# A change to a kernel

A Trainium2 kernel in raw Bass for eight cores. Each change is traced through the code before it is run; then its result is given, and at the end why.

## The inputs

From the reference program:

~~~python
D_MODEL = 2048
BATCH = 1
SEQ = 8192
DEPTH = 1
DEC_BATCH = 128
DEC_SEQ = 8
PAST_LEN = 8192
HEAD_DIM = 64
N_Q_HEADS = 16
N_KV_HEADS = 4
GROUP = N_Q_HEADS // N_KV_HEADS
ATTN_WIDTH = N_Q_HEADS * HEAD_DIM
KV_WIDTH = N_KV_HEADS * HEAD_DIM
WINDOW = 128
BLOCK = 128
CONV_CH = D_MODEL // 2
CONV_WIDTH = 31
D_FF = 256 * (-(-8 * D_MODEL // (3 * 256)))
ROPE_THETA = 10000.0
LN_EPS = 1e-5
ALPHA = (2 * DEPTH) ** 0.25
BETA = (8 * DEPTH) ** -0.25
ATTN_SCALE = HEAD_DIM ** -0.5
NEG = -1e30
N_IN = ATTN_WIDTH + 2 * KV_WIDTH + 2 * CONV_CH + 2 * D_MODEL
SPLITS = tuple(np.cumsum([ATTN_WIDTH, KV_WIDTH, KV_WIDTH, CONV_CH, CONV_CH, D_MODEL]).tolist())
def setup_inputs(seed: int = 0) -> dict:
    key = jax.random.key(seed)
    ks = jax.random.split(key, 26)
    nbuf = min(WINDOW, PAST_LEN)
    f32 = jnp.float32
    def nrm(k, shape, scale):
        return jax.random.normal(k, shape, f32) * scale
    return {
        "x_prompt": nrm(ks[0], (BATCH, SEQ, D_MODEL), 1.0),
        "x_sample": nrm(ks[1], (DEC_BATCH, DEC_SEQ, D_MODEL), 1.0),
        "c_prompt": nrm(ks[2], (BATCH, D_MODEL), 1.0),
        "c_sample": nrm(ks[3], (DEC_BATCH, D_MODEL), 1.0),
        "cache_k_win": nrm(ks[4], (DEPTH, DEC_BATCH, nbuf, N_KV_HEADS, HEAD_DIM), 1.0),
        "cache_v_win": nrm(ks[5], (DEPTH, DEC_BATCH, nbuf, N_KV_HEADS, HEAD_DIM), 1.0),
        "state_conv": nrm(ks[6], (DEPTH, DEC_BATCH, CONV_WIDTH - 1, CONV_CH), 0.5),
        "w_ada": nrm(ks[7], (DEPTH, D_MODEL, 6 * D_MODEL), 0.5 * D_MODEL ** -0.5),
        "b_ada": nrm(ks[8], (DEPTH, 6 * D_MODEL), 0.1),
        "w_in": nrm(ks[9], (DEPTH, D_MODEL, N_IN), D_MODEL ** -0.5),
        "attn_sinks": nrm(ks[10], (DEPTH, N_Q_HEADS), 0.5),
        "w_dw": nrm(ks[11], (DEPTH, CONV_WIDTH, CONV_CH), CONV_WIDTH ** -0.5),
        "b_dw": nrm(ks[12], (DEPTH, CONV_CH), 0.01),
        "cn_gain": 1.0 + nrm(ks[13], (DEPTH, CONV_CH), 0.01),
        "cn_bias": nrm(ks[14], (DEPTH, CONV_CH), 0.01),
        "w_br_attn": nrm(ks[15], (DEPTH, ATTN_WIDTH, D_MODEL), BETA * ATTN_WIDTH ** -0.5),
        "w_br_conv": nrm(ks[16], (DEPTH, CONV_CH, D_MODEL), BETA * CONV_CH ** -0.5),
        "w_out": nrm(ks[17], (DEPTH, D_MODEL, D_MODEL), BETA * D_MODEL ** -0.5),
        "ln1_gain": 1.0 + nrm(ks[18], (DEPTH, D_MODEL), 0.01),
        "ln1_bias": nrm(ks[19], (DEPTH, D_MODEL), 0.01),
        "w_ffn_gate": nrm(ks[20], (DEPTH, D_MODEL, D_FF), D_MODEL ** -0.5),
        "w_ffn_up": nrm(ks[21], (DEPTH, D_MODEL, D_FF), D_MODEL ** -0.5),
        "w_ffn_down": nrm(ks[22], (DEPTH, D_FF, D_MODEL), BETA * D_FF ** -0.5),
        "ln2_gain": 1.0 + nrm(ks[23], (DEPTH, D_MODEL), 0.01),
        "ln2_bias": nrm(ks[24], (DEPTH, D_MODEL), 0.01),
    }
~~~

## The kernel

This version passes the check below. Parts that the changes do not touch are left out, as marked.

~~~python
import numpy as np
from contextlib import ExitStack
import concourse.bass as bass
import concourse.mybir as mybir
from concourse.bass_utils import run_bass_kernel_spmd
F32 = mybir.dt.float32
BF16 = mybir.dt.bfloat16
AF = mybir.ActivationFunctionType
ALU = mybir.AluOpType
AX = mybir.AxisListType
D = 2048
NCORE = 8
# ... lines 13 to 25 left out
def start_order():
    out, t = [], 0
    for k in range(16):
        out.append(("ada", k % 2, k // 2))
        if k in (1, 3, 4, 6, 7, 9, 10):
            out.append(("T", t))
# ... lines 32 to 36 left out
GIDX = {(i, c): k for k, (i, c) in enumerate([x[1:] for x in glu_order() if x[0] == "glu"])}
CORD = (2, 3, 4, 5, 6, 7)
def pieces():
    def rows(v):
        out = []
        for b in range(8):
            out.append(("ada", v, b))
            if b > 2 and b % 2 == 1:
# ... lines 45 to 64 stand in the diff
    for j in range(16):
        out.append(("br", j))
        if j + 3 < 16:
            out.append(("gate", j + 3))
    return out
def ffn_units(th):
    lo, hi = FT[th]
    if th == 1:
# ... lines 73 to 76 left out
def ring_order():
    out = [("ada", v, b) for kind, v, b in [x for x in start_order() if x[0] == "ada"]]
    out += [("glu", i) for i in range(1, 8)] + [("k",), ("v",)] + [("q", i) for i in range(4)]
    for step in [PRE_A, PRE_B] + PIECES:
        out += [p for p in step if p[0] == "ada"]
    for kind, j in gate_order():
        if kind == "gate":
            out.append(("gate", j))
        elif j % 2 == 0:
            out.append(("brw", j // 2))
    out += [("wo", k) for k in (3, 6, 7)]
    for th in range(3):
        out += [("gu", j) for j in range(*FT[th])]
        out += [("dn", th, n, h) for n in range(4) for h in range(2)] if th < 2 else [("dl", k) for k in (1, 2)]
# ... lines 91 to 94 left out
class Flag:
    def __init__(self, sem, at):
        self.sem, self.at, self.n = sem, at, 0
    def up(self, ins, key=None):
        ins.then_inc(self.sem, 1)
        self.n += 1
        if key is not None:
            self.at[key] = self.n
    def note(self, key):
        self.at[key] = self.n
class Landed:
    def __init__(self, sem, at):
        self.sem, self.at, self.n = sem, at, 0
    def up(self, ins, key=None):
        ins.then_inc(self.sem, 16)
        self.n += 16
        if key is not None:
            self.at[key] = self.n
    def note(self, key):
        self.at[key] = self.n
class Lane:
    def __init__(self, e, flag, final):
        self.e, self.flag, self.final, self.seen = e, flag, final, {}
    def wait_ge(self, flag, key):
        value = flag.at[key] if self.final else flag.at.get(key, 0)
        if value > self.seen.get(id(flag), 0):
            self.seen[id(flag)] = value
            self.e.wait_ge(flag.sem, value)
# ... lines 123 to 125 left out
    def go(self, ins, key=None):
        self.flag.up(ins, key)
    def step(self, ins, key=None):
# ... lines 129 to 131 left out
def emit(nc, at, bank, final):
    def din(name, shape):
        return nc.dram_tensor(name, list(shape), F32, kind="ExternalInput").ap()
    def dout(name, shape):
        return nc.dram_tensor(name, list(shape), F32, kind="ExternalOutput").ap()
    def dtmp(name, shape):
        return nc.dram_tensor(name, list(shape), F32, kind="Internal").ap()
# ... lines 139 to 172 left out
    modD = dtmp("modD", [2, 17, D])
    x1D = dtmp("x1D", [9, 128, D])
    with ExitStack() as st:
        def flag(name):
            return Flag(st.enter_context(nc.semaphore(name)), at.setdefault(name, {}))
        def landed(name):
            return Landed(st.enter_context(nc.semaphore(name)), at.setdefault(name, {}))
        def place(name, shape, dt, off):
            return nc.alloc_sbuf_tensor_at(name, list(shape), dt, offset=off)
        pe_done, act_done, dve_done = flag("pe_done"), flag("act_done"), flag("dve_done")
        ring_in = [landed(f"ring{i}_in") for i in range(NRING)]
        wo_in = {k: landed(f"wo{k}_in") for k in (0, 1, 2, 4, 5)}
        dx_in, du_in, dv_in, dw_in = landed("dx_in"), landed("du_in"), landed("dv_in"), landed("dw_in")
        c_in, b_in, g0_in = landed("c_in"), landed("b_in"), landed("g0_in")
# ... lines 187 to 193 stand in the diff
        x1_out = [landed(f"x1_{i}_out") for i in range(3)]
        gs_in, gp_in, lng_in, g2_in, lng2_in = landed("gs_in"), landed("gp_in"), landed("lng_in"), landed("g2_in"), landed("lng2_in")
        xr_in = [landed(f"xr{t}_in") for t in range(9)]
        quad = [st.enter_context(nc.psum_tensor(f"quad{i}", [128, 2048], F32)) for i in range(2)]
        pair = [quad[i // 2][:, (i % 2) * 1024:(i % 2 + 1) * 1024] for i in range(4)]
        ps = [quad[i // 4][:, (i % 4) * 512:(i % 4 + 1) * 512] for i in range(8)]
        M0 = 16512
        TAB = M0 + 12800
        UT = TAB + 3072
# ... lines 203 to 207 left out
        RO = VO + 5248
        DG = RO + 10240
        MO = DG + 7936
        TM = MO + 1280
# ... lines 212 to 214 left out
        def small(name, shape, dt=F32):
            size = int(np.prod(shape[1:])) * (4 if dt == F32 else 2)
            t = place(name, shape, dt, cur[0])
            cur[0] += -(-size // 32) * 32
            assert cur[0] <= TAB
            return t
        identb = small("identb", [128, 128], BF16)
        onesf = small("onesf", [128, 128])
        csT = small("csT", [128, 16, 17], BF16)
        tW2 = place("tW2", [128, 1024], F32, cur[0])
        mod1 = small("mod1", [128, 2, 16, 17])
        mod2 = small("mod2", [128, 2, 16, 17])
        mod3 = small("mod3", [128, 2, 16, 17])
        bT = small("bT", [128, 6, 16])
        identf = small("identf", [128, 128])
        wdwT = small("wdwT", [128, 8, 31])
        cvT = small("cvT", [128, 8, 3])
        sink = small("sink", [128, 5, 4])
        nsink = small("nsink", [128, 5, 4])
        flg = small("flg", [128, 1])
        eps_t = small("eps_t", [128, 1])
        stats = small("stats", [128, 4, 6])
        mv = small("mv", [128, 2])
        rstd0 = small("rstd0", [128, 2])
        nmr0 = small("nmr0", [128, 2])
# ... lines 240 to 246 stand in the diff
        uT = place("uT", [128, 16, 1280], BF16, UT)
        qT = place("qT", [128, 8, 1152], BF16, QO)
        gluT = place("gluT", [128, 8, 1056], BF16, GLU)
        gs = place("gs", [128, 8, 608], BF16, GS)
        kT = place("kT", [128, 2, 1280], BF16, KO)
        vb = place("vb", [128, 10, 4, 65], BF16, VO)
        rcos = place("rcos", [128, 1280], F32, RO)
        rsin = place("rsin", [128, 1280], F32, RO + 5120)
# ... lines 255 to 259 left out
        diag = place("diag", [128, 31, 128], BF16, DG)
# ... lines 261 to 266 left out
        sq = [place(f"sq{i}", [128, 384], F32, TM + 6656 + 1536 * i) for i in range(2)]
# ... lines 268 to 277 left out
        qs = [place("qs0", [128, 16, 32], BF16, TM + 9728), place("qs1", [128, 16, 32], BF16, RO + 9216)]
# ... lines 279 to 305 left out
        def pool_program(e):
            pool = Lane(e, None, final)
            def load(*key):
# ... lines 309 to 313 left out
                if kind == "ada":
                    src = wa[key[1] * 8 + key[2]]
                elif kind == "glu":
                    src = w1[key[1]]
                elif kind == "k":
                    src = w1[8]
                elif kind == "v":
                    src = w1[9]
                elif kind == "q":
                    src = w1[10 + key[1]]
                elif kind == "gate":
                    src = wgt[key[1]]
                elif kind == "brw":
                    src = wbr[key[1]]
                elif kind == "wo":
                    src = wo[key[1]]
                elif kind == "gu":
                    src = w4[key[1]]
                elif kind == "dn":
# ... lines 333 to 337 left out
            for key in ORDER:
# ... lines 339 to 343 left out
                if key == ("ada", 0, 6):
# ... lines 345 to 370 left out
        def sp_program(e):
            sp = Lane(e, None, final)
            c_in.up(e.dma_start(out=craw[:], in_=cT), "all")
            b_in.up(e.dma_start(out=bT[:], in_=badaT.rearrange("p (v c) -> p v c", v=6)), "all")
            for t in range(10):
                if t == 7:
                    sp.wait_ge(pe_done, ("ada", 1, 7))
                if t >= 2:
                    sp.wait_ge(act_done, ("z", t - 2))
                    sp.wait_ge(xs_in[t % 2], t - 2)
# ... lines 381 to 389 left out
            for i8 in range(8):
                sp.wait_ge(dve_done, ("gf", i8))
                gf_out[i8 % 2].up(e.dma_start(out=cnew[i8], in_=gf[i8 % 2][:, 226:384]), i8)
            sp.wait_ge(dve_done, "kf")
            kv_out.up(e.dma_start(out=knew, in_=kf[:]))
            sp.wait_ge(act_done, "vf")
            kv_out.up(e.dma_start(out=vnew, in_=vf[:]), "all")
# ... lines 397 to 404 stand in the diff
            for t in range(8):
                gs_in.up(e.dma_start(out=g1s[t * 16:(t + 1) * 16, :], in_=modD[0, 1:17, :]), "all")
            sp.wait_ge(wo_in[5], "all")
            lng_in.up(e.dma_start(out=gain1[:], in_=lngb[0:1, :].broadcast_to([128, D])), "gain")
            sp.wait_ge(pe_done, ("br", 15))
            gp_in.up(e.dma_start(out=g1p[:], in_=modD[0, 0:1, :].broadcast_to([128, D])), "all")
            xres_in[1].up(e.dma_start(out=XS[1][:], in_=xin[TILES[1] + 1]), 1)
            sp.wait_ge(lng_in, "gain")
            lng_in.up(e.dma_start(out=bias1[:], in_=lngb[1:2, :].broadcast_to([128, D])), "all")
            xres_in[2].up(e.dma_start(out=XS[2][:], in_=xin[TILES[2] + 1]), 2)
            for p in range(9):
                sp.wait_ge(dve_done, ("x1", p))
                x1_out[p % 3].up(e.dma_start(out=x1D[TILES[p]], in_=XS[p % 3][:]), p)
                if p + 3 < 9:
                    sp.wait_ge(act_done, ("z1", p))
                    sp.wait_ge(x1_out[p % 3], p)
                    xres_in[p % 3].up(e.dma_start(out=XS[p % 3][:], in_=xin[TILES[p + 3] + 1]), p + 3)
            sp.wait_ge(act_done, ("z1", 8))
            sp.wait_ge(pe_done, ("T1", 8))
            for k in range(3):
                sp.wait_ge(x1_out[k], 6 + k)
            sp.wait_ge(pe_done, ("gu", 4))
            g2_in.up(e.dma_start(out=g2p[:], in_=modD[1, 0:1, :].broadcast_to([128, D])))
            for t in range(8):
                g2_in.up(e.dma_start(out=g2s[t * 16:(t + 1) * 16, :], in_=modD[1, 1:17, :]), "all")
            for t in range(9):
                sp.wait_ge(pe_done, ("gu", 5 + t))
                xr_in[t].up(e.dma_start(out=XR[:, t, :], in_=x1D[t]), "all")
            sp.wait_ge(pe_done, ("gu", 20))
# ... lines 434 to 436 left out
            sp.wait_ge(pe_done, ("gu", 43))
            sp.wait_ge(dw_in, "all")
            lng2_in.up(e.dma_start(out=gain2[:], in_=lngb[2:3, :].broadcast_to([128, D])), "gain")
            sp.wait_ge(lng2_in, "gain")
            lng2_in.up(e.dma_start(out=bias2[:], in_=lngb[3:4, :].broadcast_to([128, D])), "all")
            for t in range(9):
                for c in range(2 if t == 8 else 1):
                    cs = slice(c * 1024, c * 1024 + 1024) if t == 8 else slice(0, D)
                    sp.wait_ge(dve_done, ("y", t, c))
                    y_out.up(e.dma_start(out=y_main[t, :, cs], in_=XR[:, t, cs]), "all")
            sp.wait_ge(y_out, "all")
            sp.wait_ge(copy_out, "all")
            sp.wait_ge(kv_out, "all")
            sp.wait_ge(gf_out[0], 6)
            sp.wait_ge(gf_out[1], 7)
        def pe_program(e):
            pe = Lane(e, pe_done, final)
            cursor, holder = {}, {}
            def take(u, among=ALL):
# ... lines 456 to 458 left out
                if b in holder:
                    for reader in (act_done, dve_done):
                        if ("free", holder[b]) in reader.at:
                            pe.wait_ge(reader, ("free", holder[b]))
# ... lines 463 to 465 left out
            def take2(u):
                cursor[ALL] = -(-cursor.get(ALL, 0) // 2) * 2
                b = take(u)
                take(u)
                bank[u] = b
                return b
# ... lines 472 to 482 left out
            def ada_cols(v, b, among):
                r = slot("ada", v, b)[:].rearrange("p (k c) -> p k c", c=256)
                u = ("ada", v, b)
# ... lines 486 to 490 left out
                release("ada", v, b)
            def gate_row(v, q, among):
                u = ("row", v, q)
                p = ps[take(u, among)]
                for b in (2 * q, 2 * q + 1):
                    pe.wait_ge(dve_done, ("free", ("ada", v, b)))
# ... lines 497 to 526 left out
            for item in start_order():
                if item[0] == "ada":
# ... lines 529 to 553 left out
            for kind, *a in glu_order():
                if kind == "T":
                    turn_x(a[0], ALL)
                elif tuple(a) not in ((0, 0), (0, 1)):
# ... lines 558 to 571 left out
            def scores(n):
                kind, b, i = ATT[n]
                p = [ps[take(("S", n, h), (0, 1, 2, 3))] for h in range(4)]
                if kind == "p":
                    for h in range(4):
                        e.matmul(p[h][:, 0:256], lhsT=identb[:], rhs=mk[:, 1 if b == 0 else 0, :], start=True, stop=False)
                    for ab in range(2):
                        for h in range(4):
                            row = slice(32 * h, 32 * h + 32)
                            ins = e.matmul(p[h][:, 0:256], lhsT=qT[row, 2 * i + ab, b * 128:(b + 1) * 128],
                                           rhs=kT[row, ab, b * 128:b * 128 + 256], start=False, stop=(ab == 1))
                else:
# ... lines 584 to 586 left out
                    for h in range(4):
                        s = 4 * b + h
                        for ab in range(2):
                            for g in range(4):
                                row = slice(32 * g, 32 * g + 32)
                                e.matmul(p[h][row, 0:128], lhsT=qs[ab][row, s, :], rhs=kcT[row, ab, s, :], start=False, stop=(ab == 1), skip_group_check=True)
                                ins = e.matmul(p[h][row, 128:256], lhsT=qs[ab][row, s, :], rhs=kT[row, ab, 1152:1280], start=False, stop=(ab == 1),
# ... lines 594 to 603 left out
            def values(n):
# ... lines 605 to 607 left out
                pe.wait_ge(act_done, ("free", ("PT", n)))
                for h in range(4):
# ... lines 610 to 613 left out
                    else:
                        s = 4 * b + h
                        for g in range(4):
                            row = slice(32 * g, 32 * g + 32)
                            e.matmul(p[row, h * 65:(h + 1) * 65], lhsT=PT[:, h, 0, row], rhs=vcb[:, s, g, :], start=True, stop=False)
                            ins = e.matmul(p[row, h * 65:(h + 1) * 65], lhsT=PT[:, h, 1, row], rhs=vb[:, 9, g, :], start=False, stop=True)
# ... lines 620 to 627 left out
                else:
                    for h in range(4):
                        for half in range(2):
                            ins = e.transpose(out=pv[half * 64:(half + 1) * 64, h * 128:(h + 1) * 128], in_=Ob[:, h * 64:(h + 1) * 64], identity=identb[:])
                pe_done.up(ins, u)
            def conv(i8, c, h):
                u = ("conv", i8, c)
                if h == 0:
# ... lines 636 to 645 stand in the diff
                        ins = e.matmul(p[:, 256:384], lhsT=diag[:, w, :], rhs=gs[:, i8, w * 16:w * 16 + 128], start=False, stop=(w == 30),
                                       skip_group_check=True)
                pe_done.up(ins, (*u, h))
            for v, b in [a[1:] for a in PRE_A]:
                ada_cols(v, b, (4, 5))
            pe.wait_ge(rope_in, "all")
            pe.wait_ge(mask_in, "all")
# ... lines 653 to 677 stand in the diff
            turn_o(NU - 1)
            for kind, j in gate_order():
                if kind == "gate":
                    r = slot("gate", j)[:].rearrange("p (k c) -> p k c", c=256)
                    for w in range(2):
                        for c, (lo, hi) in enumerate(CH):
                            u = ("gate", j, w, c)
                            group(ps[take(u)][:, 0:384], [(r[:, kc, w * 128:(w + 1) * 128], uT[:, kc, lo:hi]) for kc in range(16)], u)
                    release("gate", j)
                    pe_done.note(("gate", j))
                    if j == 0:
                        pe.wait_ge(dve_done, "sums")
# ... lines 690 to 694 left out
                else:
                    r = slot("brw", j // 2)[:].rearrange("p (j k c) -> p j k c", j=2, c=128)
                    pe.wait_ge(dve_done, ("free", ("OT", NU - 1)))
# ... lines 698 to 708 left out
            for p, t in enumerate(TILES):
                for n2 in range(2):
                    u = ("wo", p, n2)
                    b0 = take2(u)
                    pe.wait_ge(dve_done, ("merged", 15, 2 if t >= 6 else (1 if t >= 3 else 0)))
                    for n in (2 * n2, 2 * n2 + 1):
# ... lines 715 to 723 left out
                    if n2 == 0 and p >= 2:
# ... lines 725 to 727 left out
            for th in range(3):
                lo, hi = FT[th]
                for item in ffn_units(th):
                    if item in ("T7", "T8"):
                        turn_x1(int(item[1]))
                        continue
# ... lines 734 to 744 left out
                if th < 2:
                    for n in range(4):
                        ra, rb = slot("dn", th, n, 0), slot("dn", th, n, 1)
                        for t in range(9):
                            u = ("dn", th, n, t)
# ... lines 750 to 752 left out
                        release("dn", th, n, 0)
                        release("dn", th, n, 1)
                    pe_done.note(("down", th))
                else:
                    def last(u, b0, kcs, n2, t):
                        for n in (2 * n2, 2 * n2 + 1):
                            for kc in kcs:
                                k = kc // 2
                                if k == 0:
                                    pe.wait_ge(dx_in, "all")
                                    r = dxR
                                elif k == 3:
                                    pe.wait_ge(du_in, "all")
                                    r = duR
                                elif k == 4:
                                    pe.wait_ge(dv_in, "all")
                                    r = dvR
                                elif k == 5:
                                    pe.wait_ge(dw_in, "all")
                                    r = dwR
                                else:
                                    r = slot("dl", k)
                                c0 = (kc % 2) * 2048 + n * 512
                                ins = e.matmul(ps[b0 + n % 2], lhsT=hT[:, kc, t * 128:(t + 1) * 128], rhs=r[:, c0:c0 + 512], start=(kc == 0), stop=(kc == 11))
                        if kcs[-1] == 11:
                            pe_done.up(ins, u)
# ... lines 779 to 786 stand in the diff
                act.wait_ge(pe_done, u)
                return ps[bank.get(u, 0)]
            act.wait_ge(c_in, "all")
            act.go(e.activation(out=csT[:].rearrange("p k c -> p (k c)"), in_=craw[:], func=AF.Silu), "silu")
            def z0(t):
                act.wait_ge(dve_done, ("aggr", t))
                act.go(e.activation(out=rstd0[:, t % 2:t % 2 + 1], in_=mv[:, 1:2], func=AF.Sqrt, bias=eps_t[:, 0:1], scale=1.0), ("root", t))
                act.wait_ge(dve_done, ("nmr", t))
# ... lines 795 to 797 left out
            def turned0(t):
                u = ("T0", t, 0)
                p = psum(u)
                act.go(e.activation(out=uT[:, 0:8, t * 128:(t + 1) * 128], in_=p[:].bitcast(BF16).rearrange("p (k c) -> p k c", c=128), func=AF.Copy), ("free", u))
# ... lines 802 to 808 left out
            for kind, *a in glu_order():
                if kind == "T":
# ... lines 811 to 814 left out
                    continue
# ... lines 816 to 824 left out
                act.go(e.activation(out=sgt[k % 2][:, 0:hi - lo], in_=p[:, 0:hi - lo], func=AF.Sigmoid), ("free", u))
# ... lines 826 to 829 left out
            for t in range(10):
# ... lines 831 to 834 left out
                act.go(e.activation(out=vb[:, t, :, 0:64], in_=p[:, 0:256].rearrange("p (h d) -> p h d", h=4), func=AF.Copy), ("free", u))
                act_done.note(("v", t))
            def exps(n):
                m = n % 2
                act.wait_ge(dve_done, ("negm", n))
                for h in range(4):
                    p = ps[bank.get(("S", n, h), 0)]
                    act.go(e.activation(out=P[m][:, h, :], in_=p[:, 0:256], func=AF.Exp, bias=sx[:, m, 1, h:h + 1], scale=0.125), ("free", ("S", n, h)))
                act_done.note(("exp", n))
                act.go(e.activation(out=sx[:, m, 4, :], in_=sx[:, m, 2, :], func=AF.Exp), ("esk", n))
            def conv(i8, c):
                k = SEQ.index((i8, c))
# ... lines 847 to 860 stand in the diff
                act.go(e.activation(out=PT[:].rearrange("p h k q -> p (h k q)"), in_=p[:].bitcast(BF16), func=AF.Copy), ("free", u))
                if n + 1 < NU:
# ... lines 863 to 869 stand in the diff
                for w in range(2):
                    for c in range(3):
                        u = ("gate", j, w, c)
                        if j >= 3:
                            act.wait_ge(dve_done, ("merged", j - 3, c))
                        p = psum(u)
                        act.go(e.activation(out=sg[j % 3][:, w, c * 384:(c + 1) * 384], in_=p[:, 0:384], func=AF.Sigmoid), ("free", u))
# ... lines 877 to 904 left out
            def turned1(p):
# ... lines 906 to 910 left out
                for k8 in range(8):
                    kc = 8 + k8
                    act.go(e.activation(out=mergedT[:, t, kc, :], in_=pv[:, k8, :], func=AF.Identity, bias=mod2[:, 0, kc, 0:1], scale=mod2[:, 1, kc, 0:1]), ("free", u))
# ... lines 914 to 921 left out
            for th in range(3):
                for item in ffn_units(th):
                    if item in ("T7", "T8"):
                        turned1(int(item[1]))
                        continue
# ... lines 927 to 934 left out
                    act.go(e.activation(out=(tA if k % 2 == 0 else tB)[:], in_=p[:, 0:384], func=AF.Silu), ("free", u))
# ... lines 936 to 940 left out
        def dve_program(e):
# ... lines 942 to 951 left out
            def ada_cols(v, b):
                u = ("ada", v, b)
                dst, src, row = {0: (mod1, 0, 0), 1: (mod1, 1, 1), 2: (mod3, 0, 4), 3: (mod2, 0, 2), 4: (mod2, 1, 3), 5: (mod3, 1, 5)}[v]
                p = psum(u)
                dve.go(e.tensor_tensor(out=dst[:, src, 2 * b:2 * b + 2, :], in0=p[:, 0:64].rearrange("p (j c) -> p j c", j=2)[:, :, 0:17],
                                       in1=bT[:, row, 2 * b:2 * b + 2].unsqueeze(2).to_broadcast([128, 2, 17]), op=ALU.add), ("free", u))
            def turned0(t):
                u = ("T0", t, 1)
                p = psum(u)
                dve.go(e.tensor_copy(out=uT[:, 8:16, t * 128:(t + 1) * 128], in_=p[:].bitcast(BF16).rearrange("p (k c) -> p k c", c=128)), ("free", u))
# ... lines 962 to 971 left out
            def modulate(g, kc):
                if kc == 0:
                    dve.wait_ge(act_done, ("free", ("T0", 8 if g else 6, 0)))
# ... lines 975 to 977 left out
            def modulate_s():
                dve.wait_ge(act_done, ("free", ("T0", 9, 0)))
# ... lines 980 to 983 left out
            ready, turned = [], 0
            for item in start_order():
                if item[0] == "ada":
                    ada_cols(item[1], item[2])
                    if item[1] == 1:
                        ready += [2 * item[2], 2 * item[2] + 1]
# ... lines 990 to 995 left out
                if turned == 7:
                    for kc in ready:
                        modulate(0, kc)
                    ready = []
            dve.wait_ge(const_in, "all")
            dve.go(e.tensor_scalar(out=nsink[:], in0=sink[:], scalar1=-1.0, scalar2=None, op0=ALU.mult))
            def glu(i8, c):
# ... lines 1003 to 1007 left out
                if c < 2:
                    dve.go(e.tensor_tensor(out=gluT[:, i8, lo - 96:hi - 96], in0=p[:, 0:hi - lo], in1=sgt[k % 2][:, 0:hi - lo], op=ALU.mult), ("free", u))
# ... lines 1010 to 1012 left out
                else:
                    if i8 >= 2:
                        dve.wait_ge(gf_out[i8 % 2], i8 - 2)
                    dve.step(e.tensor_tensor(out=gf[i8 % 2][:], in0=p[:, 0:384], in1=sgt[k % 2][:, 0:384], op=ALU.mult), ("free", u))
# ... lines 1017 to 1032 left out
            for kind, *a in glu_order():
# ... lines 1034 to 1043 left out
                else:
                    glu(*a)
                    if tuple(a) == (1, 0):
                        stat(7)
                    if tuple(a) == (2, 2) or a[0] > 3 or tuple(a) == (3, 2):
# ... lines 1049 to 1051 left out
            def rope(name, i, c, lo, hi, dst_a, dst_b, fp):
                n = hi - lo
                ua, ub = (name, i, c, 0), (name, i, c, 1)
                pa = psum(ua)
                dve.step(e.tensor_tensor(out=rt[0][:, 0:n], in0=pa[:, 0:n], in1=rcos[:, lo:hi], op=ALU.mult))
                dve.go(e.tensor_tensor(out=rt[1][:, 0:n], in0=pa[:, 0:n], in1=rsin[:, lo:hi], op=ALU.mult), ("free", ua))
                pb = psum(ub)
                dve.go(e.tensor_tensor(out=rt[2][:, 0:n], in0=pb[:, 0:n], in1=rsin[:, lo:hi], op=ALU.mult))
                dve.go(e.tensor_tensor(out=rt[3][:, 0:n], in0=pb[:, 0:n], in1=rcos[:, lo:hi], op=ALU.mult), ("free", ub))
                dve.step(e.tensor_tensor(out=dst_a, in0=rt[0][:, 0:n], in1=rt[2][:, 0:n], op=ALU.subtract))
                dve.go(e.tensor_tensor(out=dst_b, in0=rt[3][:, 0:n], in1=rt[1][:, 0:n], op=ALU.add), ("rope", name, i, c))
                if fp:
                    dve.go(e.tensor_tensor(out=kf[:, 0, :], in0=rt[0][:, n - 256:n], in1=rt[2][:, n - 256:n], op=ALU.subtract))
                    dve.go(e.tensor_tensor(out=kf[:, 1, :], in0=rt[3][:, n - 256:n], in1=rt[1][:, n - 256:n], op=ALU.add), "kf")
            for c, (lo, hi) in enumerate(KCH):
                rope("k", None, c, lo, hi, kT[:, 0, lo:hi], kT[:, 1, lo:hi], c == 2)
                tap(1 if c < 2 else 8)
                taps = taps[1 if c < 2 else 8:]
            def diagonal(i8, h):
# ... lines 1071 to 1077 stand in the diff
            dve.wait_ge(gf_out[1], 7)
            for i in range(4):
                for c, (lo, hi) in enumerate(CH):
                    rope("q", i, c, lo, hi, qT[:, 2 * i, lo - 128:hi - 128], qT[:, 2 * i + 1, lo - 128:hi - 128], False)
                    if i < 3 or c == 0:
                        tap(1)
                        taps = taps[1:]
                if i == 1:
                    dve.wait_ge(ident_in, "ident")
                    dve.wait_ge(kv_out, "all")
                if 1 <= i < 3:
                    diagonal(CORD[0], i - 1)
            assert not taps
            dve.fence()
            for ab in range(2):
                dve.go(e.tensor_copy(out=qs[ab][:].rearrange("p s (i t) -> p i t s", i=4),
                                     in_=qT[:, :, 1024:1152].rearrange("p (i a) (t s) -> p a i t s", a=2, s=16)[:, ab, :, :, :]), "qs")
# ... lines 1095 to 1103 left out
            def norm(n):
# ... lines 1105 to 1110 left out
                dve.step(e.tensor_tensor(out=Ob[:].rearrange("p (h d) -> p h d", h=4), in0=p[:, :, 0:64],
                                         in1=sx[:, m, 5, :].unsqueeze(2).to_broadcast([128, 4, 64]), op=ALU.mult), ("free", u))
            def turned_o(n):
# ... lines 1114 to 1116 left out
                if kind == "p":
                    dve.go(e.tensor_copy(out=qT[:, 2 * i:2 * i + 2, b * 128:(b + 1) * 128], in_=pv[:, 0:256].rearrange("p (g q) -> p g q", g=2)), ("free", u))
                else:
                    dst = qT[:, :, 1024:1152].rearrange("p (i g) (t s) -> p g i t s", g=2, s=16)
                    src = pv[:, 0:512].rearrange("p (h g x i t) -> p h g x i t", h=4, g=2, x=2, i=4)
                    for x in range(2):
                        half = slice(64 * x, 64 * x + 64)
                        for g in range(2):
                            dve.go(e.tensor_copy(out=dst[half, g, :, :, 4 * b:4 * b + 4].rearrange("p i t h -> p h i t"), in_=src[half, :, g, x, :, :]), ("free", u))
            def sums(i8, c):
                k = SEQ.index((i8, c))
                dve.wait_ge(act_done, ("sq", k))
                if FIRST[c] == (i8, c):
                    dve.step(e.tensor_copy(out=ysum[:, c, :], in_=Y[:, i8, c, :]))
                    dve.go(e.tensor_copy(out=ysq[:, c, :], in_=sq[k % 2][:]), ("sum", k))
                else:
                    dve.step(e.tensor_tensor(out=ysum[:, c, :], in0=ysum[:, c, :], in1=Y[:, i8, c, :], op=ALU.add))
                    dve.go(e.tensor_tensor(out=ysq[:, c, :], in0=ysq[:, c, :], in1=sq[k % 2][:], op=ALU.add), ("sum", k))
            dve.wait_ge(mask_in, "all")
# ... lines 1136 to 1171 stand in the diff
            dve_done.note("sums")
            turned_o(NU - 1)
            for c in range(3):
                pm = psum(("stat", c, 0))
                dve.step(e.tensor_copy(out=cm[:, c, :], in_=pm[:, 0:384]), ("free", ("stat", c, 0)))
                dve.step(e.tensor_tensor(out=cr[:, c, :], in0=cm[:, c, :], in1=cm[:, c, :], op=ALU.mult))
                pq = psum(("stat", c, 1))
                dve.step(e.tensor_tensor(out=cr[:, c, :], in0=pq[:, 0:384], in1=cr[:, c, :], op=ALU.subtract), ("free", ("stat", c, 1)))
                dve_done.note(("cvar", c))
            for c in range(3):
                dve.wait_ge(act_done, ("croot", c))
                dve.go(e.reciprocal(out=cr[:, c, :], in_=cr[:, c, :]))
                for i8 in range(8):
# ... lines 1185 to 1191 stand in the diff
                    pa = psum(ua)
                    dve.wait_ge(act_done, ("free", ("gate", j, 1, c)))
                    dve.step(e.tensor_tensor(out=tA[:], in0=pa[:, 0:384], in1=sg[j % 3][:, 0, c * 384:(c + 1) * 384], op=ALU.mult), ("free", ua))
                    pc = psum(uc)
                    dve.go(e.tensor_tensor(out=tB[:], in0=pc[:, 0:384], in1=sg[j % 3][:, 1, c * 384:(c + 1) * 384], op=ALU.mult), ("free", uc))
                    dve.step(e.tensor_tensor(out=mergedT[:, 3 * c:3 * c + 3, j, :], in0=tA[:].rearrange("p (t c) -> p t c", t=3),
                                             in1=tB[:].rearrange("p (t c) -> p t c", t=3), op=ALU.add), ("merged", j, c))
            def resid(u, n2, G, X, tw, col, first, key):
                dve.wait_ge(pe_done, u)
                p = pair[bank.get(u, 0) // 2]
                cs = slice(n2 * 1024, (n2 + 1) * 1024)
                dve.step(e.tensor_tensor(out=tw[:], in0=p[:], in1=G[:, cs], op=ALU.mult), ("free", u))
# ... lines 1204 to 1230 left out
            def turned1(p):
                t = TILES[p]
                for half in range(2 if t == 8 else 1):
# ... lines 1234 to 1236 left out
                    if t < 8:
                        for k8 in range(8):
                            kc = k0 + k8
                            dve.go(e.tensor_scalar(out=mergedT[:, t, kc, :], in0=pv[:, k8, :], scalar1=mod2[:, 1, kc, 0:1], scalar2=mod2[:, 0, kc, 0:1],
                                                   op0=ALU.mult, op1=ALU.add), ("free", u))
                    else:
                        v = tW1[:].rearrange("p (k t s) -> p k t s", t=8, s=16)
                        dve.step(e.tensor_tensor(out=v, in0=pv.rearrange("p k (t s) -> p k t s", s=16),
                                                 in1=mod2[:, 1, k0:k0 + 8, 1:17].unsqueeze(2).to_broadcast([128, 8, 8, 16]), op=ALU.mult), ("free", u))
# ... lines 1246 to 1248 left out
            for p in range(9):
# ... lines 1250 to 1252 left out
                for n2 in range(2):
                    resid(("wo", p, n2), n2, g1s if t == 8 else g1p, XS[p % 3], tW1, rs[:, p % 2, n2:n2 + 1], ALPHA, ("A1", p, n2))
                    if n2 == 0 and p > 0:
                        before1(p - 1)
                    if n2 == 1 and p > 0:
# ... lines 1258 to 1265 left out
            def mult(j, c):
                k = FIDX[(j, c)]
                u = ("gu", j, c, 1)
                dve.wait_ge(act_done, ("free", ("gu", j, c, 0)))
                p = psum(u)
                jj = j % 16
                dve.go(e.tensor_tensor(out=hT[:, jj, c * 384:(c + 1) * 384], in0=p[:, 0:384], in1=(tA if k % 2 == 0 else tB)[:], op=ALU.mult), ("free", u))
                dve_done.note(("hT*", k))
                dve_done.note(("hT", j, c))
            for th in range(3):
                lo, hi = FT[th]
                for item in ffn_units(th):
                    if item == "T8":
                        turned1(8)
                    elif item != "T7":
                        mult(*item)
                if th < 2:
                    if th == 0:
                        dve.wait_ge(g2_in, "all")
                    for n in range(4):
                        cs = slice(n * 512, (n + 1) * 512)
                        for t in range(9):
                            u = ("dn", th, n, t)
# ... lines 1289 to 1291 left out
                            dve.step(e.tensor_tensor(out=tW[:], in0=p[:], in1=(g2s if t == 8 else g2p)[:, cs], op=ALU.mult), ("free", u))
# ... lines 1293 to 1308 left out
            for t in range(9):
                for n2 in range(2):
                    resid(("dn", 2, n2, t), n2, g2s if t == 8 else g2p, XR[:, t, :], tW2, rs[:, t % 2, n2:n2 + 1], 1.0, ("A3", t, n2))
                    if n2 == 0 and t > 0:
# ... lines 1313 to 1322 left out
def build_nc():
    at, bank = {}, {}
    emit(bass.Bass("TRN2", target_bir_lowering=False), at, bank, False)
    nc = bass.Bass("TRN2", target_bir_lowering=False)
    emit(nc, at, bank, True)
# ... lines 1328 to 1331 left out
def _tile_units(units):
    parts = []
    for W in units:
        K = W.shape[0]
        parts.append(W.reshape(K // 128, 128, 128).transpose(1, 0, 2).reshape(128, -1))
# ... lines 1337 to 1342 left out
def kernel(x_prompt, x_sample, c_prompt, c_sample, cache_k_win, cache_v_win, state_conv,
# ... lines 1344 to 1354 left out
    qs = [np.concatenate([qcols[:, i, 0:32].reshape(-1), qcols[:, i, 32:64].reshape(-1)]) for i in range(4)]
    w1 = np.stack([_tile_w(w_in0[:, cols], 256)[0] for cols in glu + [ks, np.arange(1280, 1536)] + qs])
# ... lines 1357 to 1368 left out
    ba = f(b_ada)[0].reshape(6, D)
    badaT = ba[[0, 1, 3, 4, 2, 5]].reshape(6, 16, 128).transpose(2, 0, 1).reshape(128, 96)
# ... lines 1371 to 1390 left out
    for c in range(NCORE):
# ... lines 1392 to 1405 left out
        in_maps.append({k: np.ascontiguousarray(v, dtype=np.float32) for k, v in m.items()})
# ... lines 1407 to 1424 left out
    return tuple(np.ascontiguousarray(a).astype(np.float32) for a in out)
~~~

## The check

Each version is built for the chip and then run in the instruction-level simulator with its race detector on. The run must end, and the outputs must be finite and agree with the reference within bounds. A version can fail by a data race, a semaphore race, a deadlock, NaN or inf, wrong values, a read of memory that it has not written, or a refusal by the build. The simulator fills memory that was never written with NaN and refuses most reads of bytes that still belong to an earlier tile. The race detector takes semaphore waits and drains, with what follows from them, as order. Queue order serves between TensorE's matmuls and transposes, except in the row-tile case below; on another engine it does not order a compute instruction's write after an earlier compute instruction's read, whatever the distance. It also counts as data races, when nothing orders them, two engines on one PSUM bank and 32-partition quadrant, reads included; two matmuls from different row tiles of one tiling mode into one bank and quadrant; and two Pool instructions in which different Q7 cores both read or both write the same 16 partitions, the cores being counted from each operand's start partition. A wait on an engine's compute instruction covers its earlier compute instructions. Most reads of SBUF or PSUM bytes last written under another tensor's name are refused, padding included.

## Change 1, to the kernel above

~~~diff
--- before.py
+++ after.py
@@ -45,20 +45,21 @@
                 out.append(("row", v, b // 2 - 1))
         return out
     late = rows(2) + [("ada", v, 0) for v in (3, 4)] + [("row", 2, 3)] + [("ada", v, b) for b in range(1, 8) for v in (3, 4)] + rows(5) + [("row", 5, 3)]
-    conv = [("conv", i8, c, h) for i8 in CORD for c in range(3) for h in range(2)]
-    steps = [late[0:2], conv[0:2]]
-    late, conv = late[2:], conv[2:]
-    for n in (2, 2, 2, 2):
+    conv = [("conv", i8, c, h) for i8 in CORD for c in range(3) for h in range(4)]
+    steps = [late[0:2], conv[0:8]]
+    late, conv = late[2:], conv[8:]
+    for n in (4, 4, 4, 4):
         steps.append(conv[:n] + late[:2])
         late, conv = late[2:], conv[n:]
     nl, nc = len(late), len(conv)
     for n in range(32):
         steps.append(conv[nc * n // 32:nc * (n + 1) // 32] + late[nl * n // 32:nl * (n + 1) // 32])
+    free = [x for x in steps[2:] if not any(kind == "conv" and a[2] == 3 for kind, *a in x)]
     for k in range(6):
-        steps[2 + k].append(("sq", k // 3, k % 3, 1))
+        free[k].append(("sq", k // 3, k % 3, 3))
     return steps
 PRE_A, PRE_B, *PIECES = pieces()
-SEQ = [tuple(a[0:2]) for step in [PRE_B] + PIECES for kind, *a in step if kind in ("conv", "sq") and a[2] == 1]
+SEQ = [tuple(a[0:2]) for step in [PRE_B] + PIECES for kind, *a in step if kind in ("conv", "sq") and a[2] == 3]
 FIRST = {c: [x for x in SEQ if x[1] == c][0] for c in range(3)}
 def gate_order():
     out = [("gate", 0), ("gate", 1), ("gate", 2)]
@@ -187,7 +188,7 @@
         const_in, ident_in, mask_in, rope_in = landed("const_in"), landed("ident_in"), landed("mask_in"), landed("rope_in")
         state_in, cache_in = landed("state_in"), landed("cache_in")
         xs_in = [landed(f"xs{i}_in") for i in range(2)]
-        row_out = landed("row_out")
+        row_out = [landed(f"row{i}_out") for i in range(2)]
         gf_out = [landed(f"gf{i}_out") for i in range(2)]
         kv_out, copy_out, y_out = landed("kv_out"), landed("copy_out"), landed("y_out")
         xres_in = [landed(f"xres{i}_in") for i in range(3)]
@@ -240,7 +241,7 @@
         sx = small("sx", [128, 2, 6, 4])
         rs = small("rs", [128, 2, 4])
         ln = small("ln", [128, 2, 12])
-        rowq = place("rowq", [17, 512], F32, TAB)
+        rowq = [place("rowq0", [17, 512], F32, TAB), small("rowq1", [17, 512])]
         tA = place("tA", [128, 384], F32, TAB)
         tB = place("tB", [128, 384], F32, TAB + 1536)
         tW = place("tW", [128, 512], F32, TAB)
@@ -397,8 +398,9 @@
             for g in range(2):
                 for q in range(4):
                     sp.wait_ge(dve_done, ("row", g, q))
-                    row_out.up(e.dma_start(out=modD[g, :, q * 512:(q + 1) * 512], in_=rowq[:]), (g, q))
-            sp.wait_ge(row_out, (1, 3))
+                    row_out[q % 2].up(e.dma_start(out=modD[g, :, q * 512:(q + 1) * 512], in_=rowq[q % 2][:]), (g, q))
+            sp.wait_ge(row_out[0], (1, 2))
+            sp.wait_ge(row_out[1], (1, 3))
             sp.wait_ge(act_done, ("convT", 2, 7))
             xres_in[0].up(e.dma_start(out=XS[0][:], in_=xin[9]), 0)
             sp.wait_ge(pe_done, ("gate", 15))
@@ -636,10 +638,10 @@
                     p = ps[take(u, (6, 7))]
                 else:
                     p = ps[bank[u]]
-                pe.wait_ge(dve_done, ("diag", i8, h))
+                pe.wait_ge(dve_done, ("diag", i8, h // 2))
                 npc = 384 if c < 2 else 256
                 c0 = CH[c][0] - 126
-                for w in range(16 * h, 31 if h else 16):
+                for w in range(8 * h, min(31, 8 * h + 8)):
                     ins = e.matmul(p[:, 0:npc], lhsT=diag[:, w, :], rhs=gluT[:, i8, c0 + w:c0 + w + npc], start=(w == 0), stop=(w == 30),
                                    skip_group_check=True)
                     if c == 2:
@@ -653,25 +655,26 @@
             pe.wait_ge(cache_in, "all")
             pe.wait_ge(state_in, "all")
             pe.wait_ge(act_done, ("v", 9))
+            for i8, c, h in [a[1:] for a in PRE_B[0:4]]:
+                conv(i8, c, h)
             pe.wait_ge(dve_done, "qs")
             scores(0)
-            for i8, c, h in [a[1:] for a in PRE_B]:
+            for i8, c, h in [a[1:] for a in PRE_B[4:8]]:
                 conv(i8, c, h)
             for n in range(NU):
                 if n + 1 < NU:
                     scores(n + 1)
                 turn_p(n)
+                for kind, *a in PIECES[n]:
+                    if kind == "conv":
+                        conv(*a)
                 if n > 0:
                     pe.wait_ge(dve_done, ("free", ("O", n - 1)))
                     turn_o(n - 1)
                 for kind, *a in PIECES[n]:
-                    if kind == "conv":
-                        conv(*a)
-                    elif kind == "sq":
-                        continue
-                    elif kind == "row":
+                    if kind == "row":
                         gate_row(*a, (4,))
-                    else:
+                    elif kind == "ada":
                         ada_cols(*a, (4,))
                 values(n)
             pe.wait_ge(dve_done, ("free", ("O", NU - 1)))
@@ -779,8 +782,16 @@
                     for t in range(9):
                         pe.wait_ge(dve_done, ("hT", 42, t // 3))
                         pe.wait_ge(dve_done, ("hT", 43, t // 3))
-                        for n2 in range(2):
-                            last(("dn", 2, n2, t), take2(("dn", 2, n2, t)), range(0, 12), n2, t)
+                        ua, ub = ("dn", 2, 0, t), ("dn", 2, 1, t)
+                        if t == 0:
+                            ba, bb = take2(ua), take2(ub)
+                            last(ua, ba, range(0, 10), 0, t)
+                            last(ub, bb, range(0, 6), 1, t)
+                            last(ua, ba, range(10, 12), 0, t)
+                            last(ub, bb, range(6, 12), 1, t)
+                        else:
+                            last(ua, take2(ua), range(0, 12), 0, t)
+                            last(ub, take2(ub), range(0, 12), 1, t)
         def act_program(e):
             act = Lane(e, act_done, final)
             def psum(u):
@@ -847,14 +858,16 @@
                 if i8 < 2:
                     act.wait_ge(dve_done, ("cvd", i8))
                 else:
-                    act.wait_ge(pe_done, ("conv", i8, c, 1))
+                    act.wait_ge(pe_done, ("conv", i8, c, 3))
                     p = ps[bank.get(("conv", i8, c), 0)]
                     act.go(e.activation(out=Y[:, i8, c, :], in_=p[:, 0:384], func=AF.Identity, bias=cvT[:, i8, 0:1], scale=1.0), ("free", ("conv", i8, c)))
                 if k >= 2:
                     act.wait_ge(dve_done, ("sum", k - 2))
                 act.step(e.activation(out=sq[k % 2][:], in_=Y[:, i8, c, :], func=AF.Square), ("sq", k))
+            act.wait_ge(dve_done, "qs")
+            conv(*PRE_B[3][1:3])
             exps(0)
-            later = [(a[0], a[1]) for kind, *a in PRE_B if a[2] == 1]
+            later = [PRE_B[7][1:3]]
             for n in range(NU):
                 u = ("PT", n)
                 p = psum(u)
@@ -863,7 +876,7 @@
                     exps(n + 1)
                 for i8, c in later:
                     conv(i8, c)
-                later = [(a[0], a[1]) for kind, *a in PIECES[n] if kind in ("conv", "sq") and a[2] == 1]
+                later = [(a[0], a[1]) for kind, *a in PIECES[n] if kind in ("conv", "sq") and a[2] == 3]
             for i8, c in later:
                 conv(i8, c)
             def gate(j):
@@ -1071,7 +1084,7 @@
                 lo, hi = (0, 16) if h == 0 else (16, 31)
                 at = CORD.index(i8)
                 if at > 0:
-                    dve.wait_ge(pe_done, ("conv", CORD[at - 1], 2, h))
+                    dve.wait_ge(pe_done, ("conv", CORD[at - 1], 2, 2 * h + 1))
                 dve.go(e.tensor_tensor(out=diag[:, lo:hi, :], in0=identb[:].unsqueeze(1).to_broadcast([128, hi - lo, 128]),
                                        in1=wdwT[:, i8, lo:hi].unsqueeze(2).to_broadcast([128, hi - lo, 128]), op=ALU.mult), ("diag", i8, h))
             dve.wait_ge(gf_out[0], 6)
@@ -1136,36 +1149,34 @@
             for v, b in [a[1:] for a in PRE_A]:
                 ada_cols(v, b)
             biggest(0)
-            older, later = [], [(a[0], a[1]) for kind, *a in PRE_B if a[2] == 1]
+            older, later = [PRE_B[3][1:3]], [PRE_B[7][1:3]]
             for n in range(NU):
                 if n > 0:
                     norm(n - 1)
                 if n + 1 < NU:
                     biggest(n + 1)
+                for i8, c in older:
+                    sums(i8, c)
+                older, later = later, [(a[0], a[1]) for kind, *a in PIECES[n] if kind in ("conv", "sq") and a[2] == 3]
+                for kind, *a in PIECES[n]:
+                    if kind == "conv" and a[1] == 2 and a[2] == 1 and a[0] != CORD[-1]:
+                        diagonal(a[0] + 1, 0)
                 if n > 0:
                     turned_o(n - 1)
-                ready, older, later = older, later, []
                 for kind, *a in PIECES[n]:
                     if kind == "row":
                         u = ("row", *a)
                         g, q = a[0] // 4, a[1]
-                        if g + q > 0:
-                            dve.wait_ge(row_out, (g, q - 1) if q > 0 else (0, 3))
+                        if g > 0 or q > 1:
+                            dve.wait_ge(row_out[q % 2], (g, q - 2) if q > 1 else (g - 1, q + 2))
                         p = psum(u)
-                        dve.go(e.tensor_copy(out=rowq[:], in_=p[0:17, :]), ("free", u))
+                        dve.go(e.tensor_copy(out=rowq[q % 2][:], in_=p[0:17, :]), ("free", u))
                         dve_done.note(("row", g, q))
                     elif kind == "ada":
                         ada_cols(*a)
-                    elif kind == "sq":
-                        later.append((a[0], a[1]))
-                    elif kind == "conv":
-                        i8, c, h = a
-                        if c == 2 and i8 != CORD[-1]:
-                            diagonal(CORD[CORD.index(i8) + 1], h)
-                        if h == 1:
-                            later.append((i8, c))
-                for i8, c in ready:
-                    sums(i8, c)
+                for kind, *a in PIECES[n]:
+                    if kind == "conv" and a[1] == 2 and a[2] == 3 and a[0] != CORD[-1]:
+                        diagonal(a[0] + 1, 1)
             norm(NU - 1)
             for i8, c in older + later:
                 sums(i8, c)
@@ -1185,7 +1196,8 @@
                     dve.step(e.tensor_tensor(out=Y[:, i8, c, :], in0=Y[:, i8, c, :], in1=cm[:, c, :], op=ALU.subtract))
                     dve.step(e.tensor_tensor(out=Y[:, i8, c, :], in0=Y[:, i8, c, :], in1=cr[:, c, :], op=ALU.mult), ("cnorm", c, i8))
             dve.wait_ge(act_done, ("convT", 2, 7))
-            dve.wait_ge(row_out, (1, 3))
+            dve.wait_ge(row_out[0], (1, 2))
+            dve.wait_ge(row_out[1], (1, 3))
             for j in range(16):
                 for c in range(3):
                     ua, uc = ("br", j, c, 0), ("br", j, c, 1)
~~~

### Trace

1. The hunks, in order.
   - `pieces()`: taps split into four quarters (`range(4)`), PRE_B holds 8 convs, four pieces take 4, and "sq" items go to pieces without a quarter 3. `SEQ` and `FIRST` follow.
   - `row_out` becomes two semaphores, `rowq` two buffers, and `rowq1` is a new `small`.
   - SP uses both for modD and waits on both.
   - PE `conv`: 8 taps per call, `diag` flag index `h // 2`. Unit (2,0) moves before the wait on `"qs"`, and convs move before `turn_o`.
   - PE last down-projection: t == 0 interleaves two units.
   - ACT: waits for quarter 3, and conv (2,0) runs before `exps(0)`.
   - DVE: `diagonal` waits on quarter 2h+1. Sums move ahead of `turned_o`, diagonals are re-placed and row waits are per buffer.

2. The schedule in numbers. conv has 6·3·4 = 72 entries. PRE_B takes (2,0,0..3),(2,1,0..3). PIECES[0..3] take whole units (2,2),(3,0),(3,1),(3,2). The other 48 spread as `48*n//32`: [0:1],[1:3],[3:4],[4:6], and so on. NU is set in an unseen line; `PIECES` has 4+32 = 36 lists, as before. Quarter 3 at index 3, 7, 11 falls in n = 2, 5, 7. So `free` starts at n = 0,1,3,4,6,8, and the six "sq" items go there. The lists are the same objects as in `steps`, so the appends take effect. No piece finishes two units, so `SEQ` order equals ACT's processing order.

3. Do the quarters cover the taps? `range(8 * h, min(31, 8 * h + 8))` gives 0-7, 8-15, 16-23, 24-30. `start` is only at w = 0 and `stop` only at w = 30. Quarters 0,1 read diag half 0 (0..15) and quarters 2,3 half 1 (16..30), so `h // 2` matches. A later `diagonal(i8, h)` waits for quarter 2h+1 of the previous channel's c = 2, the last reader of that half. Earlier PE readers come before it.

4. Can diagonals and convs deadlock? For piece 0, DVE meets (2,2,1) and does `diagonal(3, 0)`, then the adas, then `diagonal(3, 1)`. PE's (3,0) is in piece 1. In the middle, (4,2,1) is index 9, n = 6; (4,2,3) is index 11, n = 7; (5,0,0) is index 12, n = 8. Twelve quarters are exactly eight pieces, so each next channel starts a piece later, to the last. DVE's first diagonal stands before `turned_o(n - 1)`, and PE now issues convs before `turn_o(n - 1)`. `norm(n - 1)` comes first on DVE, so `("free", ("O", n - 1))` is available. No cycle.

5. Are banks 6 and 7 freed in time? (2,0) takes one, (2,1) the other. (2,2), in piece 0, needs (2,0) free: ACT does that before `exps(0)`. (3,0), in piece 1, needs (2,1): ACT does that in iteration 0 after `exps(1)`. Generally a unit ending in piece m is read in ACT iteration m+1 after `exps(m + 2)`, and the unit two later starts no sooner than piece m+2. That `exps` needs `biggest(m + 2)` from DVE iteration m+1 and scores from PE iteration m+1, both ahead of that conv. Closed.

6. Sums. DVE starts with `older` = (2,0), `later` = (2,1); iteration 0 sums (2,0), iteration 1 (2,1), iteration 2 the unit of PIECES[0]. ACT's conv k waits for `("sum", k - 2)`: for k = 2 in ACT iteration 1 that is DVE iteration 0. For a unit in piece m, k-2 lies in a piece at most m-2 and is summed by DVE iteration m. At the end `older + later` holds the last two pieces. Each `("sq", k)` wait is met by the previous ACT iteration. `sq[k % 2]` is reused only after that sum.

7. Does (2,0) run too early? PE drops `"qs"` before it, but waits `state_in` and `("diag", 2, 0)`. That diagonal is issued by DVE in the q rope loop at i = 1, after every `glu`, and a wait covers DVE's earlier instructions, so the DVE writes of gluT and gs are ordered. Bank 6 or 7 goes through `take`, which waits for the holder's free flag. The second half waits `("diag", 2, 1)`.

8. Are ACT's early Y and sq writes, and DVE's early ysum and ysq, over live bytes? ACT has the new `act.wait_ge(dve_done, "qs")`. sq spans TM+6656 to TM+9728, exactly up to qs0. Before `"qs"` DVE ran `dve.fence()`, all ropes, and waits on `gf_out` and `kv_out`. DVE issues the ysum writes itself after that fence. The placements of Y, ysum and ysq are left out, so the aliasing rests on these waits.

9. Space for `rowq1`, in bytes from M0, taking `cur` to start there (its line is left out): identb 256, onesf 512, csT 544 make 1312. Three mods of 2176 bring 7840; bT 384, identf 512, wdwT 992, cvT 96 bring 9824. sink and nsink, 96 each, bring 10016; flg and eps 64, stats 96, then mv, rstd0 and nmr0 96 bring 10272. sx 192, rs 32, ln 96 bring 10592. With 2048 more, 12640, under 12800. tW2 spans 1312 to 5408 and misses it.

10. Row buffers. (0,0) and (0,1) need no wait; (0,2) waits row0 at (0,0), (0,3) row1 at (0,1), (1,0) row0 at (0,2), (1,1) row1 at (0,3). Each key is in the semaphore of its own parity. The next DMA on a semaphore is issued after SP sees the DVE copy that waited for the previous one, so one DMA is in flight per semaphore. The Trainium skill's DMA page asks for one semaphore per in-flight slot, and this keeps it. SP waits for (1,2) and (1,3) before reading modD; DVE waits for both before tA overwrites `rowq0`.

11. The last projection. `ba` and `bb` are two aligned pairs, so four distinct banks. ua runs kc 0-9, ub 0-5, ua 10-11, ub 6-11; `start` only at kc 0. By the skill's PSUM page `first_mm` clears one bank only, so open groups in different banks do not clear each other. `pe_done.up` fires only when `kcs[-1] == 11`, so once per unit, ua first, which is DVE's order. The dx, du, dv and dw waits still precede their reads, and taking `bb` early waits only for earlier gate/up readers, whose matmuls PE has already issued.

12. Weighing: nothing failed. The riskiest new access is ACT's write of Y and sq for (2,0) before `exps(0)`, closed by `act.wait_ge(dve_done, "qs")` behind `dve.fence()`. Left-out aliases are the remaining doubt, where a data race would appear. The forecast is a pass.

Verdict before the run: it passes the check (chance of passing: 86 in 100).

### Result

The version passed the check.

## Why change 1 passed

A near version failed with a semaphore race:

~~~text
SemaphoreRace: DVE (I-18156) waits for semaphore $127 row_out >= 16, which can be met by SP (I-661) (incremented it to 16) and also by SP (I-663) (incremented it to 32): on hardware the wait may pass after either.
~~~

From that version to this one:

~~~diff
--- before.py
+++ after.py
@@ -189,5 +189,5 @@
         state_in, cache_in = landed("state_in"), landed("cache_in")
         xs_in = [landed(f"xs{i}_in") for i in range(2)]
-        row_out = landed("row_out")
+        row_out = [landed(f"row{i}_out") for i in range(2)]
         gf_out = [landed(f"gf{i}_out") for i in range(2)]
         kv_out, copy_out, y_out = landed("kv_out"), landed("copy_out"), landed("y_out")
@@ -399,6 +399,7 @@
                 for q in range(4):
                     sp.wait_ge(dve_done, ("row", g, q))
-                    row_out.up(e.dma_start(out=modD[g, :, q * 512:(q + 1) * 512], in_=rowq[q % 2][:]), (g, q))
-            sp.wait_ge(row_out, (1, 3))
+                    row_out[q % 2].up(e.dma_start(out=modD[g, :, q * 512:(q + 1) * 512], in_=rowq[q % 2][:]), (g, q))
+            sp.wait_ge(row_out[0], (1, 2))
+            sp.wait_ge(row_out[1], (1, 3))
             sp.wait_ge(act_done, ("convT", 2, 7))
             xres_in[0].up(e.dma_start(out=XS[0][:], in_=xin[9]), 0)
@@ -1168,5 +1169,5 @@
                         g, q = a[0] // 4, a[1]
                         if g > 0 or q > 1:
-                            dve.wait_ge(row_out, (g, q - 2) if q > 1 else (g - 1, q + 2))
+                            dve.wait_ge(row_out[q % 2], (g, q - 2) if q > 1 else (g - 1, q + 2))
                         p = psum(u)
                         dve.go(e.tensor_copy(out=rowq[q % 2][:], in_=p[0:17, :]), ("free", u))
@@ -1196,5 +1197,6 @@
                     dve.step(e.tensor_tensor(out=Y[:, i8, c, :], in0=Y[:, i8, c, :], in1=cr[:, c, :], op=ALU.mult), ("cnorm", c, i8))
             dve.wait_ge(act_done, ("convT", 2, 7))
-            dve.wait_ge(row_out, (1, 3))
+            dve.wait_ge(row_out[0], (1, 2))
+            dve.wait_ge(row_out[1], (1, 3))
             for j in range(16):
                 for c in range(3):
~~~

The easiest place to break was the completion count of the modD row stores. With two buffers, DVE waits only for the store two rows back, so two stores can be in flight at once: before the copy of row (0,2) DVE waits for (0,0), while the store of (0,1) may still be running.

In the near version both stores raised one `row_out`. A wait for 16 was meant for the first store, but the second store's increment could meet it as well. The message names exactly that: `row_out >= 16`, met by SP (I-661) or by SP (I-663). That these are the stores of rows (0,0) and (0,1), and the wait the one before row (0,2), is likely; the message does not name rows.

The passing version raises `row_out[q % 2]` and waits on `row_out[q % 2]`. On each semaphore the next store follows a DVE copy that itself waited for the previous store, so one store at most is outstanding and each value has one source.

The rule stands in the Trainium skill's DMA page: one semaphore per in-flight slot. The message shows the fault that it prevents. The older kernel had one `rowq` and waited for `(g, q - 1)`, so its single semaphore had one store in flight.

On a chip. No chip run of this version is shown, and a pass in the simulator leaves that open.

The trace in hindsight. The forecast was right. Step 10 decided it: it followed parity keys and found one DMA in flight per semaphore, which is what the near version lacked. Step 12 named another access, ACT's early write of Y and sq, as the riskiest; the near run shows only the row semaphore failing. Step 8 rested on left-out placements of Y, ysum and ysq, and step 9 on a left-out start of `cur`. The pass settles both doubts for the simulator: no race was reported and the build took `rowq1` under its `TAB` assert.

To carry over. When a staging buffer for DMA stores is doubled, check that its completion semaphore is split too: a wait two stores back on a shared count can be met by the newer store, unless that store's increment is ordered after the wait or after the increments that the wait counts.
